# A change to a kernel

A Trainium2 kernel in raw Bass. Each change is traced through the code before it is run; then its result is given, and at the end why.

## The inputs

From the reference program:

~~~python
D_MODEL = 2048
BATCH = 1
SEQ = 256
DEPTH = 2
RET_HEAD_DIM = 256
RET_HEADS = (D_MODEL // 2) // RET_HEAD_DIM
RET_WIDTH = RET_HEADS * RET_HEAD_DIM
RET_CHUNK = 128
POOL_WINDOWS = (2, 4, 8, 16)
POOL_WIDTH = D_MODEL - RET_WIDTH
POOL_GROUP = POOL_WIDTH // len(POOL_WINDOWS)
EVEN_IN = 4 * RET_WIDTH + POOL_WIDTH
ATTN_HEAD_DIM = 64
ATTN_Q_HEADS = D_MODEL // ATTN_HEAD_DIM
ATTN_KV_HEADS = ATTN_Q_HEADS // 8
ATTN_GROUP = ATTN_Q_HEADS // ATTN_KV_HEADS
ATTN_Q_WIDTH = ATTN_Q_HEADS * ATTN_HEAD_DIM
ATTN_KV_WIDTH = ATTN_KV_HEADS * ATTN_HEAD_DIM
ODD_IN = ATTN_Q_WIDTH + 2 * ATTN_KV_WIDTH
WINDOW = 128
ATTN_BLOCK = 128
D_FF = 5632
CONV_WIDTH = 3
N_EVEN = (DEPTH + 1) // 2
N_ODD = DEPTH // 2
DEEPNORM_ALPHA = (2 * DEPTH) ** 0.25
DEEPNORM_BETA = (8 * DEPTH) ** -0.25
LN_EPS = 1e-5
kernel_name = 'hybrid_retention_pool_swa_sink_convffn'
_drawn_inputs = setup_inputs
def setup_inputs(seed: int = 0) -> dict:
    key = jax.random.key(seed)
    ks = jax.random.split(key, 16)
    def nrm(k, shape, scale):
        return jax.random.normal(k, shape, jnp.float32) * scale
    return {
        'x': nrm(ks[0], (BATCH, SEQ, D_MODEL), 1.0),
        'ln_gain': 1.0 + nrm(ks[1], (DEPTH, 2, D_MODEL), 0.02),
        'ln_bias': nrm(ks[2], (DEPTH, 2, D_MODEL), 0.02),
        'even_w_in': nrm(ks[3], (N_EVEN, D_MODEL, EVEN_IN), D_MODEL ** -0.5),
        'pool_w': nrm(ks[4], (N_EVEN, len(POOL_WINDOWS), POOL_GROUP, POOL_GROUP), POOL_GROUP ** -0.5),
        'pool_scale': 1.0 + nrm(ks[5], (N_EVEN, POOL_WIDTH), 0.1),
        'even_w_out': nrm(ks[6], (N_EVEN, D_MODEL, D_MODEL), DEEPNORM_BETA * D_MODEL ** -0.5),
        'attn_w_qkv': nrm(ks[7], (N_ODD, D_MODEL, ODD_IN), D_MODEL ** -0.5),
        'attn_b_qkv': nrm(ks[8], (N_ODD, ODD_IN), 0.02),
        'attn_sinks': nrm(ks[9], (N_ODD, ATTN_Q_HEADS), 0.5),
        'attn_w_out': nrm(ks[10], (N_ODD, ATTN_Q_WIDTH, D_MODEL), DEEPNORM_BETA * ATTN_Q_WIDTH ** -0.5),
        'ffn_w_in': nrm(ks[11], (DEPTH, D_MODEL, 2 * D_FF), D_MODEL ** -0.5),
        'ffn_conv_w': nrm(ks[12], (DEPTH, CONV_WIDTH, 2 * D_FF), CONV_WIDTH ** -0.5),
        'ffn_conv_b': nrm(ks[13], (DEPTH, 2 * D_FF), 0.02),
        'ffn_w_out': nrm(ks[14], (DEPTH, D_FF, D_MODEL), DEEPNORM_BETA * D_FF ** -0.5),
    }
def setup_inputs(seed=0):
    import zlib
    import numpy as np
    out = dict(_drawn_inputs(seed))
    spreads = {}
    factors = {'attn_b_qkv': 8.0, 'attn_sinks': 5.103, 'ffn_conv_b': 6.075}
    for name, (base, spread) in spreads.items():
        noise = np.random.default_rng([zlib.crc32(name.encode()), seed]).standard_normal(out[name].shape)
        drawn = base * np.exp(spread * noise) if base else spread * noise
        out[name] = jnp.asarray(drawn.astype(out[name].dtype))
    for name, factor in factors.items():
        out[name] = (out[name] * factor).astype(out[name].dtype)
    return out
~~~

## The kernel

This version passes the check below. Parts that the changes do not touch are left out, as marked.

~~~python
from contextlib import ExitStack
import numpy as np
import concourse.bass as bass
from concourse import mybir
F32 = mybir.dt.float32
F32R = mybir.dt.float32r
ALU = mybir.AluOpType
ACT = mybir.ActivationFunctionType
AX_X = mybir.AxisListType.X
P = 128
SEQ, D = 256, 2048
TOK = SEQ // P
KT = D // P
COLS = 512
GK = 4
KG = KT // GK
NCH = D // COLS
D_FF = 5632
FC = D_FF // COLS
# ... lines 20 to 33 left out
U_BANKS = {6: (0, 1, 2, 3), 7: (6, 7, 2, 3)}
U_HALVES = {6: (1, 0), 7: (0, 1)}
ARENA = 14864
FRONT = 8720
RING = 6
HI_LEAD, LO_LEAD = 4, 3
EVEN_COLS = [0, 512, 1024, 1536, 2048, 2560, 4096, 4608, 3072, 3584]
EVEN_OUT_KG = [2, 3, 0, 1]
ODD_COLS = [2048, 0, 512, 1024, 1536]
ODD_OUT_ORDER = [(0, 0), (1, 0), (0, 1), (1, 1), (0, 2), (1, 2), (2, 0), (2, 1), (0, 3), (1, 3), (2, 2), (2, 3)] + \
                [(3, kg) for kg in range(KG)]
ODD_OUT_BANKS = [0, 2, 4, 0]
ODD_OUT_ENDS = {9: 0, 10: 1, 12: 2}
S_EVEN_IN = 0
S_EVEN_OUT = S_EVEN_IN + len(EVEN_COLS) * KG
S_FFN0 = S_EVEN_OUT + NCH * KG
DUOS = FC // 2
PRODUCTS = 7
G_AT, V_AT, Q_AT, C_AT = [0] * FC, [0] * FC, [0] * DUOS, [0] * DUOS
FFN_GROUPS = 0
def place(table, i, n):
    global FFN_GROUPS
    table[i] = FFN_GROUPS
    FFN_GROUPS += n
for chunk in (0, 1):
    place(G_AT, chunk, KG)
    place(V_AT, chunk, KG)
for duo in range(DUOS):
    place(G_AT, 2 * duo + 2, KG)
    place(V_AT, 2 * duo + 2, KG)
    place(Q_AT, duo, PRODUCTS)
    if 2 * duo + 3 < FC:
        place(G_AT, 2 * duo + 3, KG)
        place(V_AT, 2 * duo + 3, KG)
    place(C_AT, duo, KG)
TAIL_AT = FFN_GROUPS
FFN_GROUPS += NCH
S_ODD_IN = S_FFN0 + FFN_GROUPS
S_ODD_OUT = S_ODD_IN + len(ODD_COLS) * KG
# ... lines 73 to 79 stand in the diff
        for l in range(2) for p in range(DUOS) for i, n in SUM_COUNTS.items()}
SLOT_OF = [s for s in range(S_END) if s not in SUMS or SUMS[s][0] == SUM_24]
LOAD_OF = {s: i for i, s in enumerate(SLOT_OF)}
FORMS = 8
X_11, X_21, D_3, X_12, X_22, D_1, D_2, D_4 = range(FORMS)
FORM_AT = {X_12: 0, X_22: 1, D_1: 2, D_2: 3, D_3: 4, D_4: 5}
READS = 9
FILL_X, FILL_RET, FILL_LN0, FILL_LN1, FILL_ATT, FILL_LN2 = 0, 8, 12, 20, 28, 36
FILL_LN = [FILL_LN0, FILL_LN1, FILL_LN2]
ATT_FILLS = 8
ATT_FILL_AT = {-7: [0], -5: [1], 0: [2, 3], 1: [4], 3: [5], 5: [6], 7: [7]}
FIRST_STEPS = [(0, 6), (0, 0), (0, 7), (0, 1), (0, 5), (0, 2), (0, 3), (1, 4), (1, 0), (1, 5), (1, 1), (1, 2), (1, 3),
               (2, 0), (2, 1), (2, 4), (2, 5), (2, 2), (2, 3), (3, 0), (3, 1), (3, 2), (3, 3), (3, 4), (3, 5)]
ENDS = 3
END_TURNS = {6: 0, 8: 1, 11: 2}
HALVES_BY = [1, 4, 5, 8]
def fill_bank(n):
    return 4 + n % 4
def turns(n):
    return n - ATT_FILLS if n >= FILL_LN2 else n
TP_EVEN = 0
TP_FFN0 = TP_EVEN + 12
TP_ODD = TP_FFN0 + 4 * FC
TP_FFN1 = TP_ODD + 1 + KT // 2
TP_FFN = [TP_FFN0, TP_FFN1]
RET_AT = 24
PARAMS_AT = 19
POOL_AT = 32
ATT_AT = S_ODD_IN + 2 * KG
BURSTS = PAIRS + 3
class Count:
    def __init__(self):
        self.n = 0
def build_trunk(nc, x, ln_gain, ln_bias, even_w_in, pool_w, pool_scale, even_w_out, attn_w_qkv, attn_b_qkv,
                attn_sinks, attn_w_out, ffn_w_in, ffn_conv_w, ffn_conv_b, ffn_w_out,
                decay, pool_taps, distance, out):
    tiled = lambda w: w.rearrange("(t p) n -> p t n", p=P)
    w_even_in, w_even_out = tiled(even_w_in[0]), tiled(even_w_out[0])
    w_qkv, w_att_out = tiled(attn_w_qkv[0]), tiled(attn_w_out[0])
    w_ffn_in = [tiled(ffn_w_in[l]) for l in range(2)]
    w_ffn_out = [tiled(ffn_w_out[l]) for l in range(2)]
    x_t = x[0].rearrange("(a p) d -> p a d", p=P)
    out_t = out[0].rearrange("(a p) d -> p a d", p=P)
    with ExitStack() as ctx:
        sb = lambda name, shape, dt=F32: ctx.enter_context(nc.sbuf_tensor(name, shape, dt))
        sem = lambda name: ctx.enter_context(nc.semaphore(name))
        xres = sb("xres", [P, TOK, D])
        T = sb("T", [P, KT, 2 * SEQ], F32R)
        with nc.sbuf_tensor("w_lo", [P, RING, GK, COLS], F32R) as w_lo:
            pass
        raw = sb("raw", [P, RING, GK, COLS])
        w_hi = sb("w_hi", [P, RING, GK, COLS], F32R)
        with nc.sbuf_tensor("pw", [P, 4, 2, 256], F32) as pw:
            pass
        gT = sb("gT", [P, TPC, 2 * SEQ], F32R)
        ident = sb("ident", [P, P])
        taps = sb("taps", [P, 8, FT])
        qk_bias = sb("qk_bias", [P, 18])
        p_scale = sb("p_scale", [P, 8])
        stats = sb("stats", [P, TOK, NCH + 1, 6])
        mean_var = sb("mean_var", [P, TOK, 2])
        rstd = sb("rstd", [P, TOK])
        shift = sb("shift", [P, 1])
        last_rstd = sb("last_rstd", [P, 1])
# ... lines 144 to 155 stand in the diff
            a = arena[:, used_words[0]:used_words[0] + n]
            used_words[0] += n
            assert used_words[0] <= ARENA, used_words[0]
            names = "abcd"[:len(shape)]
            if len(shape) > 1:
                a = a.rearrange(f"p ({' '.join(names)}) -> p {' '.join(names)}",
                                **{c: s for c, s in zip(names, shape)})
            return a
        qT = take(8, SEQ)
        kT = take(8, SEQ)
        v_nat = take(TOK, RW)
        uT = take(8, HALO + SEQ)
        y_nat = take(TOK, RW)
        rows = y_nat[:, 0].rearrange("p (t n) -> p t n", n=P)
        rows2 = y_nat[:, 1].rearrange("p (t n) -> p t n", n=P)
        prow, prow2 = rows[0:FT], rows2[0:18]
        probs = take(2, 3 * P)
        sums = [arena[:, used_words[0]:used_words[0] + 4 * (HALO + SEQ)].rearrange("p (a b) -> p a b", a=4)]
        dec = take(RH, 3 * P)
        sums.insert(0, take(4, HALO + SEQ))
        counts = take(4, HALO)
        pooledT = qT
        poolT = kT
        silu_g = v_nat
        r_stats = sb("r_stats", [P, TOK * RH, 6])
        r_mv = sb("r_mv", [P, TOK * RH, 2])
        r_std = sb("r_std", [P, TOK * RH, 1])
        used_words[0] = 0
        aqT = take(KT, SEQ)
        akT = take(KVH, SEQ)
        oT = take(KT, SEQ)
        av = take(TOK, KVH * AD)
        S = take(2, 2, 3 * P)
        PT = take(2, 3 * P)
        dist = take(3 * P)
        v_bias = take(KVH * AD)
        m_pair, nm, es, rs, rinv = (sb(f"att{i}", [P, PAIRS, 2, 2]) for i in range(5))
        neg_sink = sb("neg_sink", [P, AH, 2])
        sink_row = sb("sink_row", [P, AH])
        used_words[0] = 0
        lnp = take(2, D)
        half = sb("half", [P, 2, 2, SEQ])
# ... lines 198 to 211 left out
        hi_ready = sem("hi_ready")
        lo_ready = sem("lo_ready")
# ... lines 214 to 220 left out
        used = sem("used")
# ... lines 222 to 252 left out
        summed = sem("summed")
# ... lines 254 to 256 left out
        quad_read = sem("quad_read")
# ... lines 258 to 304 left out
        def form_value(f):
            if f == D_3:
                return diff
            g, a = {X_11: (0, 0), D_2: (0, 0), X_21: (0, 1), D_1: (0, 1), X_12: (1, 0), D_4: (1, 0), X_22: (1, 1)}[f]
            return gated[:, g, :, P * a:P * a + P]
        def ffn_counts(l):
            return S_FFN[l], TP_FFN[l], (2 * DUOS + NCH) * l
        @block.sync
        def _(sp):
            def load(s, source):
                i = LOAD_OF[s]
                if i >= RING:
                    sp.wait_ge(used, SLOT_OF[i - RING] + 1)
                sp.dma_start(raw[:, i % RING], source).then_inc(raw_landed[i % RING], 16)
            def load_params(m):
                l, which = divmod(m, 2)
                sp.dma_start(lnp[:, 0], ln_gain[l, which:which + 1, :].to_broadcast([P, D])) \
                    .then_inc(lnp_landed, 16)
                sp.dma_start(lnp[:, 1], ln_bias[l, which:which + 1, :].to_broadcast([P, D])) \
                    .then_inc(lnp_landed, 16)
            def cols(c, n=COLS):
                return slice(c, c + n)
            def even_in(s):
                c, kg = divmod(s - S_EVEN_IN, KG)
                load(s, w_even_in[:, GK * kg:GK * kg + GK, cols(EVEN_COLS[c])])
            def hidden(l, s, c, value):
                for kg in range(KG):
                    load(s + kg, w_ffn_in[l][:, GK * kg:GK * kg + GK, cols(c * COLS + value * D_FF)])
            def out_block(l, s, c, n):
                load(s, w_ffn_out[l][:, GK * c:GK * c + GK, cols(n * COLS)])
            def ffn(l):
                base = S_FFN[l]
                def chunk(c):
                    hidden(l, base + G_AT[c], c, 0)
                    hidden(l, base + V_AT[c], c, 1)
                chunk(0)
                chunk(1)
                for p in range(DUOS):
                    a, b = 2 * p, 2 * p + 1
# ... lines 344 to 351 stand in the diff
                    for i in range(KG):
                        out_block(l, s + i, (a, b)[i % 2], 2 + i // 2)
                for n in range(NCH):
                    if n == 2:
                        sp.wait_ge(used, base + Q_AT[DUOS - 1] + PRODUCTS)
                        load_params(2 * l + 1)
                    out_block(l, base + TAIL_AT + n, FC - 1, n)
            for n in range(NCH):
                if n == 0:
                    sp.dma_start(xres[:, :, cols(0, 256)], x_t[:, :, cols(0, 256)]).then_inc(x_first, 16)
                    for k in range(GK):
                        sp.dma_start(raw[:, 0, k], w_even_in[:, k, cols(EVEN_COLS[0])]) \
                            .then_inc(first_landed[k] if k < GK - 1 else raw_landed[0], 16)
                        if k == 0:
                            sp.dma_start(xres[:, :, cols(256, 256)], x_t[:, :, cols(256, 256)]) \
                                .then_inc(x_landed[0], 16)
                else:
                    sp.dma_start(xres[:, :, cols(n * COLS)], x_t[:, :, cols(n * COLS)]).then_inc(x_landed[n], 16)
                    if n == 1:
                        for k in range(GK):
                            sp.dma_start(raw[:, 1, k], w_even_in[:, GK + k, cols(EVEN_COLS[0])]) \
                                .then_inc(second_landed[k] if k < GK - 1 else raw_landed[1], 16)
                    else:
                        even_in(n)
            for s in range(NCH, 10):
                even_in(s)
            sp.dma_start(prow2[0:8, 1], pool_scale[0].rearrange("(t p) -> t p", p=P)).then_inc(const_landed, 16)
            sp.dma_start(prow2[:, 0], attn_b_qkv[0, 0:18 * P].rearrange("(t p) -> t p", p=P)) \
                .then_inc(const_landed, 16)
            for l in range(2):
                for k in range(CONV):
                    sp.dma_start(prow[:, 4 * l + k], ffn_conv_w[l, k].rearrange("(t p) -> t p", p=P)) \
                        .then_inc(const_landed, 16)
                sp.dma_start(prow[:, 4 * l + 3], ffn_conv_b[l].rearrange("(t p) -> t p", p=P)) \
                    .then_inc(const_landed, 16)
            sp.dma_start(dec, decay).then_inc(const_landed, 16)
            sp.dma_start(counts, pool_taps[0:1, :, 0:HALO].to_broadcast([P, 4, HALO])).then_inc(const_landed, 16)
            sp.dma_start(pw[:], pool_w[0].rearrange("g (t p) n -> p g t n", p=P)).then_inc(const_landed, 16)
            sp.dma_start(sink_row[:], attn_sinks.to_broadcast([P, AH])).then_inc(const_landed, 16)
# ... lines 391 to 439 left out
        def _(act):
# ... lines 441 to 500 left out
            def ln_root(m, a):
                act.wait_ge(var_ready, 2 + TOK * m + a)
                nc.scalar.activation(rstd[:, a:a + 1], mean_var[:, a, 1:2], ACT.Sqrt, bias=ln_eps[:],
# ... lines 504 to 568 left out
            def feed_forward(l):
                base, tp, _ = ffn_counts(l)
                gp = 2 * FC * l
                def kind_halves(c, value, bank, ended):
                    for q in range(2):
                        halves(tp + 4 * c + 2 * value + q, bank + 2 * q, ended)
                def chunk_gelu(c, q):
                    gelu(gp + 2 * c + q + 1, q)
                def form_high(p, f):
# ... lines 578 to 581 left out
                    else:
                        act.wait_ge(formed, 4 * (DUOS * l + p) + (D_3, D_1, D_2, D_4).index(f) + 1)
                    nc.scalar.activation(form_at(f)[:, :, 0], form_value(f), ACT.Copy).then_inc(form_hi, 1)
                def gated_high(q):
                    act.wait_ge(gated_out, gp + 2 * (FC - 1) + q + 1)
# ... lines 587 to 605 left out
                kind_halves(0, 1, 4, s)
                for j in range(KG):
                    high(s + j + HI_LEAD)
                s = base + V_AT[1]
                kind_halves(1, 0, 0, s)
                for j in range(KG):
                    high(s + j + HI_LEAD)
                    if j in (1, 2):
                        chunk_gelu(1, j - 1)
                    if j == 2:
                        for f in (X_11, X_21, D_3):
                            form_high(0, f)
                for p in range(DUOS):
                    a, b, x = 2 * p + 2, 2 * p + 3, 4 * (p % 2)
                    y = 4 - x
                    s = base + G_AT[a]
                    if p == 0:
                        kind_halves(1, 1, 4, s)
                        for j in range(KG):
                            high(s + j + HI_LEAD)
                            if j == 2:
                                form_high(p, X_12)
                                form_high(p, X_22)
                            if j == 3:
                                for f in (D_1, D_2, D_4):
                                    form_high(p, f)
                    else:
                        for j in range(KG):
                            if j == 0:
                                act.wait_ge(used, s)
                                form_high(p, X_11)
                                form_high(p, X_21)
                            high(s + j + HI_LEAD)
                            if j == 0:
                                form_high(p, D_3)
                                form_high(p, X_12)
                            if j == 1:
                                form_high(p, X_22)
                                form_high(p, D_1)
                            if j == 2:
                                form_high(p, D_2)
                                form_high(p, D_4)
                    s = base + V_AT[a]
                    kind_halves(a, 0, x, s)
                    for j in range(KG):
# ... lines 651 to 662 stand in the diff
                        kind_halves(b, 0, x, s)
                        for j in range(KG):
                            high(s + j + HI_LEAD)
                            if j in (1, 2):
                                chunk_gelu(b, j - 1)
                        s = base + C_AT[p]
                        kind_halves(b, 1, y, s)
# ... lines 670 to 676 stand in the diff
                        gated_high(j - 1)
                    if j == 3:
                        scale_gain(2 * l + 1)
            feed_forward(0)
            def attention(s):
                b = s - 1 - ATT_AT
                if 0 <= b - 2 < PAIRS:
                    act.wait_ge(att_turned, b - 1)
                    nc.scalar.activation(PT, ps[:, 6:8, 0:3 * P], ACT.Copy).then_inc(att_pt, 1)
                for j in ATT_FILL_AT.get(s - S_ODD_OUT, ()):
                    act.wait_ge(att_out, 2 * j + 2)
                    if j >= 2:
                        act.wait_ge(used, S_ODD_OUT)
                    nc.scalar.activation(att_tiles(j)[:, :, 0:SEQ], oT[:, 2 * j:2 * j + 2], ACT.Copy).then_inc(t_hi, 1)
                if 0 <= b < PAIRS:
                    act.wait_ge(att_max, b + 1)
                    for a in range(2):
                        for blk, (lo, n) in enumerate(((0, P), (P, 2 * P))):
                            nc.scalar.activation(S[:, b % 2, a, lo:lo + n], S[:, b % 2, a, lo:lo + n], ACT.Exp,
                                                 bias=nm[:, b, a, blk:blk + 1],
                                                 accum_out=rs[:, b, a, blk:blk + 1])
                    nc.scalar.activation(es[:, b], es[:, b], ACT.Exp).then_inc(att_exp, 1)
            norm_fill(1, S_ODD_IN)
            for s in range(S_ODD_IN + 1, S_FFN1 - 2):
                if s == S_ODD_IN + KG:
                    act.wait_ge(akv_ready, 1)
                    act.wait_ge(added, TP_ODD)
                    nc.scalar.activation(half[:, TP_ODD % 2], ps[:, 0:2, 0:SEQ], ACT.Copy).then_inc(half_out, 1)
                if s == S_ODD_IN + KG + 2:
                    act.wait_ge(added, TP_ODD + 1)
                    act.dma_start(akT[64:128, 0:KVH:2], akT[0:64, 0:KVH:2]).then_inc(key_copied, 16)
                    act.dma_start(akT[0:64, 1:KVH:2], akT[64:128, 1:KVH:2]).then_inc(key_copied, 16)
                cc = (s - S_ODD_IN) // KG - 2
                if (s - S_ODD_IN) % KG == 0 and 0 <= cc < 4:
                    for q in range(2):
                        halves(TP_ODD + 1 + 2 * cc + q, q_bank(cc) + 2 * q, s)
                attention(s)
                high(s + HI_LEAD)
# ... lines 715 to 734 left out
        def _(dve):
# ... lines 736 to 741 left out
            def low(s):
                if s >= S_END:
                    return
                dve.wait_ge(hi_ready, s + 1)
                vec.tensor_tensor(lo_at(s), raw_at(s), w_hi[:, s % RING].bitcast(F32),
                                  ALU.subtract).then_inc(lo_ready, 1)
# ... lines 748 to 827 left out
            def second_half_norm(m, s):
# ... lines 829 to 833 left out
                low(s + 2)
# ... lines 835 to 838 left out
                low(s + 3)
                norm_low(m, 7)
            def projection_norm(m, bank, count_in, s):
                low(s + 1)
# ... lines 843 to 872 left out
            vec.memset(ln_eps[:], EPS)
# ... lines 874 to 881 left out
            low(KG)
            for s in range(1, S_EVEN_OUT):
# ... lines 884 to 902 left out
                if s > 1:
                    low(s + LO_LEAD)
# ... lines 905 to 942 left out
            for s in range(S_EVEN_OUT, S_FFN0 - 2):
# ... lines 944 to 948 left out
                low(s + LO_LEAD)
            projection_norm(0, 2, (proj_added, NCH), S_FFN0)
            def feed_forward(l):
                base, tp, outs = ffn_counts(l)
                gp = 2 * FC * l
# ... lines 954 to 969 left out
                            chain(ins)
                        else:
                            ins.then_inc(conv_done, 1)
                def gate_pair(c, q, bank):
                    convolve(c, 0, q, conv_g, bank)
                def value_pair(c, q, bank):
                    to = gated[:, c % 2]
                    convolve(c, 1, q, to, bank)
                    dve.wait_ge(gelu_out, gp + 2 * c + q + 1)
                    vec.tensor_tensor(to[:, 2 * q:2 * q + 2], to[:, 2 * q:2 * q + 2], conv_g[:, 2 * q:2 * q + 2],
                                      ALU.mult).then_inc(gated_out, 1)
                def gated_low(q):
                    dve.wait_ge(g_hi, 2 * l + q + 1)
                    vec.tensor_tensor(T[:, 2 * q:2 * q + 2, SEQ:2 * SEQ], gated[:, 0, 2 * q:2 * q + 2],
                                      T[:, 2 * q:2 * q + 2, 0:SEQ].bitcast(F32), ALU.subtract) \
                        .then_inc(g_ready, 1)
                def form_low(p, f):
                    dve.wait_ge(form_hi, FORMS * (DUOS * l + p) + f + 1)
                    vec.tensor_tensor(form_at(f)[:, :, 1], form_value(f), form_at(f)[:, :, 0].bitcast(F32),
                                      ALU.subtract).then_inc(form_ready, 1)
                def first_forms(p):
                    dve.wait_ge(gated_out, gp + 4 * p + 2)
                    vec.tensor_tensor(diff, form_value(X_11), form_value(X_21), ALU.subtract).then_inc(formed, 1)
                    for f in (X_11, X_21, D_3):
                        form_low(p, f)
                def second_forms(p):
                    n = 4 * (DUOS * l + p)
                    dve.wait_ge(gated_out, gp + 4 * p + 4)
                    vec.tensor_tensor(form_value(D_1), form_value(X_22), form_value(X_21), ALU.subtract) \
                        .then_inc(formed, 1)
                    form_low(p, X_12)
                    dve.wait_ge(formed, n + 2)
                    vec.scalar_tensor_tensor(form_value(D_2), form_value(D_1), -1.0, form_value(X_11),
                                             ALU.mult, ALU.subtract).then_inc(formed, 1)
                    form_low(p, X_22)
                    dve.wait_ge(formed, n + 3)
                    vec.scalar_tensor_tensor(form_value(D_4), form_value(X_12), -1.0, form_value(D_2),
                                             ALU.mult, ALU.subtract).then_inc(formed, 1)
# ... lines 1008 to 1019 stand in the diff
                    dve.wait_ge(summed, n + 1)
                    vec.tensor_tensor(raw_at(q + SUM_124), raw_at(q + SUM_12), raw_at(q + W_22), ALU.add) \
                        .then_inc(summed, 1)
                def last_weight_sum(p):
                    q, n = base + Q_AT[p], 4 * (DUOS * l + p)
                    dve.wait_ge(*landed(q + W_21))
                    dve.wait_ge(summed, n + 3)
                    vec.tensor_tensor(raw_at(q + SUM_ALL), raw_at(q + SUM_124), raw_at(q + W_21), ALU.add) \
                        .then_inc(summed, 1)
                def take_product(p, i, bank, a, n, sign, before=0):
                    r, c = READS * (DUOS * l + p), slice(COLS * n, COLS * n + COLS)
                    if before:
                        dve.wait_ge(quad_read, r + before)
                    vec.scalar_tensor_tensor(xres[:, a, c], ps[:, bank], sign / ALPHA, xres[:, a, c],
                                             ALU.mult, ALU.add).then_inc(quad_read, 1)
                for j in range(1, 8):
                    low(base + j + LO_LEAD)
                    if j in (5, 6):
                        gate_pair(0, j - 5, None)
                s = base + G_AT[1]
                for j in range(KG):
                    if j < 2:
                        value_pair(0, j, 4)
                    low(s + j + LO_LEAD)
                s = base + V_AT[1]
                for j in range(KG):
                    if j < 2:
                        gate_pair(1, j, 0)
                    low(s + j + LO_LEAD)
                    if j == 2:
                        first_forms(0)
                for p in range(DUOS):
                    a, b, x = 2 * p + 2, 2 * p + 3, 4 * (p % 2)
                    y = 4 - x
                    s = base + G_AT[a]
                    for j in range(KG):
                        if p == 0 and j < 2:
                            value_pair(1, j, 4)
                        if p > 0 and j == 0:
                            dve.wait_ge(used, s)
                            add_chunk(3, 4 - x + 2, ffn_added)
                            first_forms(p)
                        low(s + j + LO_LEAD)
                        if j == 1:
                            second_forms(p)
                        if j == 2:
                            last_forms(p)
                    s = base + V_AT[a]
                    for j in range(KG):
# ... lines 1069 to 1095 stand in the diff
                    take_product(p, 8, x + 3, 1, 0, 1.0, 6)
                    low(s + 5 + LO_LEAD)
                    low(s + 6 + LO_LEAD)
                    if b < FC:
                        s = base + G_AT[b]
                        for j in range(KG):
                            if j < 2:
                                value_pair(a, j, y)
                            low(s + j + LO_LEAD)
                        s = base + V_AT[b]
                        for j in range(KG):
                            if j < 2:
                                gate_pair(b, j, x)
                            low(s + j + LO_LEAD)
                        s = base + C_AT[p]
                        for j in range(KG):
                            if j < 2:
                                value_pair(b, j, y)
                            if j == 2:
                                dve.wait_ge(used, s + 2)
                                add_chunk(2, x, ffn_added)
                            low(s + j + LO_LEAD)
# ... lines 1118 to 1131 stand in the diff
                m, out0, s1 = 2 * l + 1, outs + 2 * DUOS, tail + NCH
                def last_piece_added(i):
                    c = slice(3 * COLS + 256 * i, 3 * COLS + 256 * i + 256)
                    if i == 0:
                        dve.wait_ge(last_piece, 1)
                    else:
                        dve.wait_ge(used, s1)
                    vec.scalar_tensor_tensor(xres[:, 1, c], ps[:, last_bank(3) + 1 - i, 0:256], 1.0 / ALPHA,
                                             xres[:, 1, c], ALU.mult, ALU.add).then_inc(ffn_added, 1)
                    dve.wait_ge(ffn_added, out0 + NCH + i)
                    return vec.bn_stats(stats[:, 1, NCH - 1 + i], xres[:, 1, c])
                def last_rescaled(q):
                    vec.scalar_tensor_tensor(xres[:, 1, columns(q)], xres[:, 1, columns(q)], last_rstd[:],
                                             lnp[:, 1, columns(q)], ALU.mult, ALU.add).then_inc(last_second, 1)
                low(s1)
                dve.wait_ge(used, s1 - ENDS)
                add_chunk(0, last_bank(0), ffn_added, out0 + 1)
                for n in range(1, NCH):
                    dve.wait_ge(last_half, HALVES_BY[m] - NCH + 1 + n)
                    ins = add_half(0, n, last_bank(n))
                    if n == 1 and l == 0:
                        low(s1 + 1)
                    if n == 1 and l == 1:
                        dve.wait_ge(gain_ready, m + 1)
                        vec.tensor_tensor(xres[:, 1, columns(0)], xres[:, 1, columns(0)], lnp[:, 0, columns(0)],
                                          ALU.mult).then_inc(last_gained, 1)
                chain(ins)
                def second_half(n):
                    dve.wait_ge(used, s1 - NCH + 1 + n)
                    return add_half(1, n, last_bank(n) + 1, (ffn_added, out0 + 1 + n))
                if l == 0:
                    first_half_norm(m, second_half)
                    chain(second_half(3))
                    second_half_norm(m, s1)
                else:
                    inverse_root(m, 0, [columns(0), columns(1)])
                    vec.scalar_tensor_tensor(shift[:], mean_var[:, 0, 0:1], -1.0, rstd[:, 0:1],
                                             ALU.mult, ALU.mult).then_inc(shift_ready, 1)
                    rescale(0, columns(0))
# ... lines 1171 to 1227 left out
            for s in range(S_ODD_IN + 1, S_FFN1 - 2):
# ... lines 1229 to 1261 left out
                low(s + LO_LEAD)
# ... lines 1263 to 1265 left out
        def _(pe):
            mm = nc.tensor.matmul
            def ready(s):
                pe.wait_ge(lo_ready, s + 1)
# ... lines 1270 to 1330 left out
            def first_step(s, k):
# ... lines 1332 to 1338 left out
                ready(s) if last else pe.wait_ge(first_lo, (GK - 1) * s + k + 1)
# ... lines 1340 to 1342 left out
            def start_chunk():
# ... lines 1344 to 1362 left out
                for kg in range(2, KG):
                    for part in range(2):
# ... lines 1365 to 1367 left out
                        for k in (2 * part, 2 * part + 1):
                            pe.wait_ge(first_lo, (GK - 1) * kg + k + 1) if k < GK - 1 else ready(kg)
# ... lines 1370 to 1381 left out
            def ends_first(blocks, each):
                for s, src, tile, bank, start, stop in blocks:
                    ready(s)
# ... lines 1385 to 1395 left out
            def token_halves(s0, m):
# ... lines 1397 to 1408 left out
                for kg in (0, 1):
                    rows(kg)
                    ready(s0 + kg)
# ... lines 1412 to 1422 left out
                for kg in (0, 1, 2):
# ... lines 1424 to 1430 left out
                    if kg == 0:
                        ready(s0 + 2)
# ... lines 1433 to 1436 left out
                ready(s0 + 3)
# ... lines 1438 to 1445 left out
            for s in range(KG, S_EVEN_OUT):
# ... lines 1447 to 1456 left out
                ready(s)
# ... lines 1458 to 1518 left out
            for i in range(NCH * KG - ENDS):
# ... lines 1520 to 1531 left out
                ready(s)
# ... lines 1533 to 1549 left out
                mm(ps[:, bank], ident[:], xres[:, 1, 0:COLS], start=True, stop=False)
                pe.wait_ge(mean_diag, 1)
                mm(ps[:, bank], diag_mean[:], lnp[:, 0, 0:COLS], start=False, stop=False)
                pe.wait_ge(std_diag, 1)
                mm(ps[:, bank], diag_std[:], lnp[:, 1, 0:COLS], start=False, stop=True).then_inc(last_mixed, 1)
            def form_product(s, f, bank, start, stop=True, more=False):
                for k in range(GK):
                    x_hi, x_lo = form_at(f)[:, k, 0], form_at(f)[:, k, 1]
                    w, last = w_hi[:, s % RING, k], stop and k == GK - 1
                    mm(ps[:, bank], x_hi, w, start=start and k == 0, stop=False, skip_group_check=more)
                    mm(ps[:, bank], x_hi, lo_at(s)[:, k], start=False, stop=False, skip_group_check=more)
                    ins = mm(ps[:, bank], x_lo, w, start=False, stop=last, skip_group_check=more)
                return ins
            def feed_forward(l):
                base, tp, outs = ffn_counts(l)
                token_halves(base, 2 * l)
                def turn_gate():
                    pe.wait_ge(half_out, tp + 2)
                    for j in range(TPC):
                        for a in range(TOK):
                            ins = nc.tensor.transpose(ps[:, 2 + j // 2, SEQ * (j % 2) + P * a:SEQ * (j % 2) + P * a + P],
                                                      tokens(tp + a)[:, P * j:P * j + P], ident[:])
                    ins.then_inc(gate_turned, 1)
                def hidden(at, bank, waits=(), gate=False):
                    s = base + at
                    for kg in range(KG):
                        if kg == 1 and gate:
                            turn_gate()
                        ready(s + kg)
                        turned_block(s + kg, kg, range(bank, bank + TPC), waits if kg == 0 else ()).then_inc(used, 1)
                def evicted(c, value):
                    n = tp + 4 * c + 2 * value
                    return (added, n + 1), (added, n + 2)
                def quad(p, x):
                    s, r = base + Q_AT[p], READS * (DUOS * l + p)
                    pe.wait_ge(form_ready, FORMS * (DUOS * l + p + 1))
                    pe.wait_ge(*evicted(2 * p + 2, 0)[1])
                    ready(s)
# ... lines 1588 to 1605 stand in the diff
                        s, bank = base + C_AT[p] + i, x + 2 * (i // 2)
                        ready(s)
                        if i % 2 == 0:
                            pe.wait_ge(*waits[i // 2])
                        for a, f in enumerate(((X_11, X_21), (X_12, X_22))[i % 2]):
                            ins = form_product(s, f, bank + a, i % 2 == 0, i % 2 == 1)
                        ins.then_inc(used, 1)
                hidden(V_AT[0], 4, gate=True)
                hidden(G_AT[1], 0, evicted(0, 0))
                hidden(V_AT[1], 4, evicted(0, 1))
                for p in range(DUOS):
                    a, b, x = 2 * p + 2, 2 * p + 3, 4 * (p % 2)
                    y, r = 4 - x, READS * (DUOS * l + p)
                    hidden(G_AT[a], x, evicted(1, 0) if p == 0 else evicted(a - 1, 1))
                    hidden(V_AT[a], y, evicted(1, 1) if p == 0 else ((ffn_added, outs + 2 * p - 1),
                                                                     (ffn_added, outs + 2 * p)))
                    quad(p, x)
                    waits = ((quad_read, r + 7), (quad_read, r + READS))
                    if b < FC:
                        hidden(G_AT[b], x, waits)
                        hidden(V_AT[b], y, evicted(a, 1))
                        waits = evicted(b, 0)
                    pair_output(p, x, waits)
                s, c = base + TAIL_AT, FC - 1
                pe.wait_ge(g_ready, 2 * l + 2)
                pe.wait_ge(*evicted(c, 1)[1])
                ready(s)
                for a in range(TOK):
                    ins = plain_tile(s, T, 0, last_bank(0) + a, a, True, True)
                ins.then_inc(used, 1)
                pe.wait_ge(ffn_added, outs + 2 * DUOS)
                ends = [(s + n, T, 0, last_bank(n), True, True) for n in range(1, NCH)]
                ends_first(ends, True)
                if l == 0:
                    ends_second(ends, 1)
                else:
                    ends_second(ends[:-1], None)
                    last_block(ends[-1][0])
                    last_rows(outs + 2 * DUOS)
# ... lines 1645 to 1690 left out
            for s in range(S_ODD_IN + KG, S_ODD_OUT):
                c, kg = divmod(s - S_ODD_IN - KG, KG)
                ready(s)
# ... lines 1694 to 1703 left out
            for i, (n, kg) in enumerate(ODD_OUT_ORDER[:-ENDS]):
# ... lines 1705 to 1714 left out
                ready(s)
# ... lines 1716 to 1738 left out
    before = np.where(j > i, j - i - P, MASKED)
# ... lines 1740 to 1758 left out
~~~

## The check

Each version is built for the chip and then run in the instruction-level simulator with its race detector on. The run must end, and the outputs must be finite and agree with the reference within bounds. A version can fail by a data race, a semaphore race, a deadlock, NaN or inf, wrong values, a read of memory that it has not written, or a refusal by the build. The simulator fills memory that was never written with NaN and refuses most reads of bytes that still belong to an earlier tile. The race detector takes semaphore waits and drains, with what follows from them, as order. Queue order serves between TensorE's matmuls and transposes, except in the row-tile case below; on another engine it does not order a compute instruction's write after an earlier compute instruction's read, whatever the distance. It also counts as data races, when nothing orders them, two engines on one PSUM bank and 32-partition quadrant, reads included; two matmuls from different row tiles of one tiling mode into one bank and quadrant; and two Pool instructions in which different Q7 cores both read or both write the same 16 partitions, the cores being counted from each operand's start partition. A wait on an engine's compute instruction covers its earlier compute instructions. Most reads of SBUF or PSUM bytes last written under another tensor's name are refused, padding included.

## Change 1, to the kernel above

~~~diff
--- before.py
+++ after.py
@@ -73,7 +73,7 @@
 S_FFN1 = S_ODD_OUT + NCH * KG
 S_END = S_FFN1 + FFN_GROUPS
 S_FFN = [S_FFN0, S_FFN1]
-SUM_12, W_11, W_22, SUM_24, SUM_124, W_21, SUM_ALL = range(PRODUCTS)
+SUM_12, W_11, SUM_24, W_22, SUM_124, W_21, SUM_ALL = range(PRODUCTS)
 SUM_PLACES = {SUM_12: 1, SUM_124: 0, SUM_ALL: 1}
 SUM_COUNTS = {SUM_12: 1, SUM_24: 2, SUM_124: 3, SUM_ALL: 4}
 SUMS = {S_FFN[l] + Q_AT[p] + i: (i, 4 * (DUOS * l + p) + n)
@@ -144,12 +144,12 @@
         minus = sb("minus", [P, P])
         diag_mean = sb("diag_mean", [P, P])
         diag_std = sb("diag_std", [P, P])
-        ln_eps = sb("ln_eps", [P, 1])
         with nc.sbuf_tensor("sum_lo", [P, 2, GK, COLS], F32R) as sum_lo:
             with nc.sbuf_tensor("front", [P, FRONT - 2 * D], F32):
                 with nc.sbuf_tensor("forms", [P, FORMS - 2, TPC, 2, P], F32R) as forms:
                     pass
         arena = sb("arena", [P, ARENA])
+        ln_eps = sb("ln_eps", [P, 1])
         used_words = [0]
         def take(*shape):
             n = int(np.prod(shape))
@@ -344,8 +344,8 @@
                     chunk(a + 2)
                     q, s = base + Q_AT[p], base + C_AT[p]
                     out_block(l, q + W_11, a, 0)
+                    out_block(l, q + SUM_24, a, 1)
                     out_block(l, q + W_22, b, 1)
-                    out_block(l, q + SUM_24, a, 1)
                     out_block(l, q + W_21, b, 0)
                     if b + 2 < FC:
                         chunk(b + 2)
@@ -651,12 +651,12 @@
                         high(s + j + HI_LEAD)
                         if j in (1, 2):
                             chunk_gelu(a, j - 1)
+                    kind_halves(a, 1, y, base + V_AT[a] + KG)
                     s = base + Q_AT[p]
                     for j in range(PRODUCTS):
                         high(s + j + HI_LEAD)
                     if b < FC:
                         s = base + G_AT[b]
-                        kind_halves(a, 1, y, base + V_AT[a] + KG)
                         for j in range(KG):
                             high(s + j + HI_LEAD)
                         s = base + V_AT[b]
@@ -670,7 +670,6 @@
                         for j in range(KG):
                             high(s + j + HI_LEAD)
                 s = base + C_AT[DUOS - 1]
-                kind_halves(FC - 1, 1, 4, s)
                 for j in range(KG + 2):
                     high(s + j + HI_LEAD)
                     if j in (1, 2):
@@ -1008,12 +1007,14 @@
                 def last_forms(p):
                     for f in (D_1, D_2, D_4):
                         form_low(p, f)
-                def weight_sums(p):
-                    q, n = base + Q_AT[p], 4 * (DUOS * l + p)
+                def first_weight_sum(p):
+                    q = base + Q_AT[p]
                     dve.wait_ge(*landed(q + W_11))
                     dve.wait_ge(*landed(q + SUM_24))
                     vec.tensor_tensor(raw_at(q + SUM_12), raw_at(q + W_11), raw_at(q + SUM_24), ALU.add) \
                         .then_inc(summed, 1)
+                def weight_sums(p):
+                    q, n = base + Q_AT[p], 4 * (DUOS * l + p)
                     dve.wait_ge(*landed(q + W_22))
                     vec.tensor_tensor(raw_at(q + SUM_24), raw_at(q + SUM_24), raw_at(q + W_22), ALU.add) \
                         .then_inc(summed, 1)
@@ -1069,27 +1070,31 @@
                         if j < 2:
                             gate_pair(a, j, x)
                         if j == 1:
+                            first_weight_sum(p)
+                            continue
+                        if j == 2:
                             weight_sums(p)
+                            low(s + 1 + LO_LEAD)
                         low(s + j + LO_LEAD)
                     s = base + Q_AT[p]
                     low(s + LO_LEAD)
                     dve.wait_ge(used, s + 1)
+                    take_product(p, 0, x, 1, 1, -1.0)
                     last_weight_sum(p)
-                    take_product(p, 0, x, 1, 1, -1.0)
                     low(s + 1 + LO_LEAD)
                     dve.wait_ge(used, s + 2)
                     take_product(p, 1, x + 1, 0, 0, 1.0)
                     low(s + 2 + LO_LEAD)
                     dve.wait_ge(used, s + 3)
-                    take_product(p, 2, x, 0, 1, -1.0)
+                    take_product(p, 2, x + 3, 1, 1, -1.0, 1)
                     low(s + 3 + LO_LEAD)
                     dve.wait_ge(used, s + 4)
-                    take_product(p, 3, x + 3, 1, 1, -1.0, 1)
+                    take_product(p, 3, x, 0, 1, -1.0)
                     low(s + 4 + LO_LEAD)
                     dve.wait_ge(used, s + 5)
-                    take_product(p, 4, x + 1, 0, 1, -1.0, 3)
+                    take_product(p, 4, x + 1, 0, 1, -1.0, 4)
                     take_product(p, 5, x + 1, 1, 0, 1.0)
-                    take_product(p, 6, x + 1, 1, 1, -1.0, 4)
+                    take_product(p, 6, x + 1, 1, 1, -1.0, 3)
                     dve.wait_ge(used, s + 6)
                     take_product(p, 7, x + 2, 0, 0, 1.0, 2)
                     dve.wait_ge(used, s + 7)
@@ -1118,14 +1123,15 @@
                 tail, c = base + TAIL_AT, FC - 1
                 s = base + C_AT[DUOS - 1]
                 for j in range(KG):
+                    if j < 2:
+                        value_pair(c, j, 4)
+                    low(s + j + LO_LEAD)
+                    if j == 1:
+                        gated_low(0)
                     if j == 2:
+                        gated_low(1)
                         dve.wait_ge(used, s + 2)
                         add_chunk(2, 0, ffn_added)
-                    low(s + j + LO_LEAD)
-                    if j < 2:
-                        value_pair(c, j, 4)
-                    else:
-                        gated_low(j - 2)
                 dve.wait_ge(used, tail)
                 add_chunk(3, 2, ffn_added)
                 low(tail + LO_LEAD)
@@ -1588,18 +1594,18 @@
                     form_product(s + SUM_12, D_1, x, True).then_inc(used, 1)
                     ready(s + W_11)
                     form_product(s + W_11, X_11, x + 1, True).then_inc(used, 1)
+                    ready(s + SUM_24)
+                    form_product(s + SUM_24, D_3, x + 3, True).then_inc(used, 1)
                     ready(s + W_22)
                     pe.wait_ge(quad_read, r + 1)
                     form_product(s + W_22, D_4, x, False, more=True).then_inc(used, 1)
-                    ready(s + SUM_24)
-                    form_product(s + SUM_24, D_3, x + 3, True).then_inc(used, 1)
                     ready(s + SUM_124)
                     pe.wait_ge(quad_read, r + 2)
                     form_product(s + SUM_124, D_2, x + 1, False, more=True).then_inc(used, 1)
                     ready(s + W_21)
                     form_product(s + W_21, X_12, x + 2, True).then_inc(used, 1)
                     ready(s + SUM_ALL)
-                    pe.wait_ge(quad_read, r + 4)
+                    pe.wait_ge(quad_read, r + 3)
                     form_product(s + SUM_ALL, X_22, x + 3, False, more=True).then_inc(used, 1)
                 def pair_output(p, x, waits):
                     for i in range(KG):
~~~

### Trace

1. Hunks in order.
 - `PRODUCTS` order: SUM_24 becomes 2 and W_22 becomes 3, which moves `SUMS`.
 - `ln_eps` [P,1] is allocated after `arena`.
 - SP loads SUM_24 before W_22.
 - ACT `kind_halves(a,1,y,...)` moves before the product highs, and the last duo's separate call waiting on `used >= s` goes.
 - DVE `weight_sums` is split. `low(Q+0)` moves from j=1 to j=2.
 - DVE takes 2 and 3 swap, the `before` counts change, and take 0 precedes `last_weight_sum`.
 - DVE last-chunk order changes.
 - PE products 2 and 3 swap, and the SUM_ALL wait goes from r+4 to r+3.

2. Load order. Loaded slots per duo, in slot order, are Q+1 (W_11), Q+2 (SUM_24), Q+3 (W_22) and Q+5 (W_21). SP issues exactly these in this order. `SUMS` is built from the names, so the SUM_24 entry follows to Q+2 with count 2. Ring of six: W_11 needs `used >= G+3`, SUM_24 G+4, W_22 V+1, W_21 V+2. None needs a product of the same quad.

3. Allocation. sum_lo 4096 + front 4624 + forms 6144 = 14864 words, equal to `ARENA`. The nested blocks are entered and left immediately before `arena`, so both start at one base as before, and the new `ln_eps` lies past the end of forms. Its writer is still `vec.memset(ln_eps[:], EPS)`. The space changes by alignment at most.

4. Does the `continue` lose a low? DVE in V_AT[a], with Q=V+4: j=0 does low(V+3). j=1 does the gate pair and first sum. j=2 does weight_sums, low(Q+0), low(Q+1). j=3 does low(Q+2), and then low(Q+3) follows at Q. Every slot appears once in order, so `lo_ready >= s+1` keeps its meaning. SUM_124 needs unsplit SUM_12, and low(Q+0) comes after it; if low writes in place (`lo_at` is left out) the value is still right.

5. Can ACT and DVE block each other here? ACT j=0 high(Q+0) needs summed n+1, which follows gate pairs fed by `kind_halves(a,0,...)`, already issued. ACT j=2 high(Q+2) needs summed n+2. DVE reaches that at j=2 having needed only landed(W_22), hence used V+1; PE has ready(V) from low(V) in the G loop. DVE low(Q+2) at j=3 then needs ACT j=2. No cycle forms, and the middle duo p=2 gets its `ffn_added` from the G-loop j=0 add.

6. Same-engine writes after reads on DVE. The SUM_24 add overwrites raw(SUM_24), which the SUM_12 add read, with only landed(W_22) between. Likewise low(Q+4) may overwrite SUM_124, which `last_weight_sum` read, now directly in front of it. Do semaphores order these? Not on the printed lines. The version before has both pairs with equally no wait, and distance does not count for the detector, so the edit creates no new unordered pair. How `vec` and `lo_at` are defined is left out, so this stays a residual doubt. W_22 is similar: low(Q+3) follows SUM_124's read of it, and ACT has waited n+2 only; the old slot had the same gap.

7. W_11 is read by the SUM_12 add, then low(Q+1) writes it. That low waits hi_ready Q+2, and ACT had earlier waited summed n+1 for high(Q+0). This pair is ordered.

8. SUM_ALL takes place 1, which SUM_12 held. `dve.wait_ge(used, s + 1)` stands ahead of take 0 and `last_weight_sum`, so PE has finished reading SUM_12. ACT high(Q+6) waits summed n+4; PE needs it only for the last product. The landed(W_21) wait after take 0 needs V+2, already passed.

9. PE banks by hand. SUM_12→x (used s+1); W_11→x+1 (s+2); SUM_24→x+3 start (s+3); W_22→x accumulating after r+1 (s+4); SUM_124→x+1 after r+2 (s+5); W_21→x+2 (s+6); SUM_ALL→x+3 after r+3 (s+7). Bank x+3 starts fresh at s+3; its old readers are covered by `evicted(2p+2,0)[1]` at quad entry.

10. DVE takes: 0 x (r+1), 1 x+1 (r+2), 2 x+3 (r+3), 3 x (r+4), 4-6 x+1 (r+5..7), 7 x+2, 8 x+3. SUM_ALL's wait r+3 is precisely take 2. Is any take reading a bank PE writes? Take 2 holds x+3 until r+3. Take 3 reads x after s+4 while PE goes to x+1, x+2, x+3. Next writes to x and x+1 wait r+7, and those to x+2 and x+3 wait r+9. No collision.

11. xres dependencies. (1,1): take 0, take 2 with before 1, take 6 with before 3. (0,1): take 3, take 4 with before 4. (0,0): take 1, take 7 with before 2. (1,0): take 5, take 8 with before 6. Signs and destinations stay with their products, so the arithmetic is unchanged up to the order of adds.

12. `kind_halves(a,1)` earlier. It waits used V+4 = Q, which PE reaches with no product weights. The half buffers need gate pairs a consumed: `chunk_gelu(a, 0/1)` has run in ACT's V loop, and DVE's gate pairs need nothing later from ACT. It reads banks y..y+3 while PE works in x..x+3. PE's next y write is hidden(V_AT[b]) with `evicted(a,1)`. The order of half copies is unchanged.

13. Last duo, p=4, a=10, x=0, y=4. The old call used bank 4 and waited used C; that wait is gone. What did it cover? `gated_high` writes T, going by `gated_low`'s read (its body is left out). T's last readers are the hidden V_AT[10] blocks, complete at used V+4, which `kind_halves` still waits. Forms are in `forms` and apparently gT, not T. gated[0] is overwritten by value_pair(10) only after DVE waited used s+7 of the quad, which covers all form reads.

14. DVE tail, C=Q+7. j=0: value 0, low(C+3). j=1: value 1, low(C+4), gated_low(0), needing ACT j=1: high(C+5), used C, T1 loaded at used Q+6. j=2: low(C+5), gated_low(1), needing ACT j=2: high(C+6), whose load waits used C+1. PE gives C+1 from ready(C) and quad_read r+7, both already issued. Then add_chunk(2,0) waits C+2 while PE writes banks 2 and 3 under r+9. j=3: low(C+6). No cycle. `ffn_added` increments keep their order, chunk 2 then chunk 3.

15. `load_params` still waits Q+7 before lnp overwrites the sum_lo bytes.

16. Weighing. The riskiest new access is SUM_ALL accumulating into x+3, read early by take 2; `pe.wait_ge(quad_read, r + 3)` closes it. The doubt left is the same-engine read/write pairs of step 6, which existed in equal form. No certain fault is found, so the forecast is a pass.

Verdict before the run: it passes the check (chance of passing: 85 in 100).

### Result

The version passed the check. It also gave the right result on a Trainium2 chip.

## Why change 1 passed

A near version failed with a data race:

~~~text
RaceCondition: Single-core race (core 0)
READ(arena) without proper synchronization with prior op WRITE(sum_lo) which is DVE instruction #303, but this READ is only synchronized with DVE instructions through #302.
Prior Instruction I-3447 : DVE TensorTensor wait:S[hi_ready]>=81 out=[dt.float32r@sum_lo_set+2048:[[4096, 128], [1, 2048]]] in=[dt.float32@arena_set+2048:[[14864, 128], [1, 2048]], dt.float32@w_hi_set+4096:[[12288, 128], [1, 2048]]] op=AluOpType.subtract  update:S[lo_ready]++1
[cut]
~~~

From that version to this one:

~~~diff
--- before.py
+++ after.py
@@ -1072,6 +1072,8 @@
                         if j == 1:
                             first_weight_sum(p)
+                            continue
                         if j == 2:
                             weight_sums(p)
+                            low(s + 1 + LO_LEAD)
                         low(s + j + LO_LEAD)
                     s = base + Q_AT[p]
~~~

The easiest break is the life of SUM_12 after `weight_sums` is split. `first_weight_sum` makes it at j=1, and the SUM_124 add in `weight_sums` reads `raw_at(q + SUM_12)` again at j=2. `low` on slot Q+0 writes over it: the message shows input `arena_set+2048` and output `sum_lo_set+2048`. Both tensors share one base, because the nested allocation closes directly before `arena`.

In the near version j=1 runs straight on to `low(s + j + LO_LEAD)`, which is `low(V+4)` = `low(Q+0)`. For layer 0, duo 0, that slot is 56 + 24 = 80, matching `hi_ready>=81`, and 80 mod 6 = 2 matches `w_hi_set+4096`. The later arena read is likely the SUM_124 add. Its `dve.wait_ge(summed, n + 1)` covers the first sum, likely #302, but not the low, #303. By value, too, that add would read the residue instead of the sum (not run).

Here `continue` skips the low at j=1, and `low(s + 1 + LO_LEAD)` issues it after `weight_sums(p)`. Slots still go low in order: V+3, Q+0, Q+1, Q+2. The message fits the rule: a DVE read after a DVE write of the same bytes needs a semaphore wait or an explicit drain. The Trainium skill's VectorE page reports stale reads on the chip for two consecutive DVE instructions with no semaphore between them.

The trace in hindsight. The forecast was right. Step 4 decided it: "SUM_124 needs unsplit SUM_12, and low(Q+0) comes after it" is exactly what the near version breaks. Step 16 instead named SUM_ALL on bank x+3 as the riskiest access; its `r + 3` wait recounts correctly.

The load waits G+3, G+4, V+1 and V+2, the sum 4096 + 4624 + 6144 = 14864, and the tail load waits Q+6 and C+1 all hold.

Steps 4, 6 and 13 leaned on left-out definitions (`lo_at`, `vec`, the body of `gated_high`). The message confirms that SUM_12's low lands on its own bytes. The pass settles step 6's write-after-read doubt for the checker only. Nothing printed orders those pairs.

To carry over. When a group of sums is split so that one intermediate is made earlier, check that the in-place low of that intermediate is issued only after its last unsplit reader, and compare addresses across tensor names that share one base.
